# A change to a kernel

A Trainium2 kernel in raw Bass. Each change is traced through the code before it is run; then its result is given, and at the end why.

## The inputs

From the reference program:

~~~python
D_MODEL = 1024
BATCH = 1
SEQ = 1024
DEPTH = 1
CHUNK = 64
Q_BLOCK = 128
NORM_EPS = 1e-6
GDN_HEADS = 4
GDN_HEAD_DIM = 128
GDN_WIDTH = GDN_HEADS * GDN_HEAD_DIM
CONV_WIDTH = 4
MLA_HEADS = 8
MLA_NOPE_DIM = 64
MLA_ROPE_DIM = 32
MLA_V_DIM = 64
MLA_Q_RANK = 256
MLA_KV_RANK = 128
MLA_WIDTH = MLA_HEADS * MLA_V_DIM
ROPE_THETA = 10000.0
MIX_WIDTH = GDN_WIDTH + MLA_WIDTH
D_FF = 4 * D_MODEL
IN_SIZES = (GDN_WIDTH, GDN_WIDTH, GDN_WIDTH, GDN_WIDTH, GDN_HEADS, GDN_HEADS,
            MLA_Q_RANK, MLA_KV_RANK, MLA_ROPE_DIM)
IN_WIDTH = 4 * GDN_WIDTH + 2 * GDN_HEADS + MLA_Q_RANK + MLA_KV_RANK + MLA_ROPE_DIM
CONV_WIDTH_2 = 512
CONV_GROUPS = 8
CONV_TAPS = 3
N_HEADS = 8
HEAD_DIM = 64
ATTN_WIDTH = N_HEADS * HEAD_DIM
D_FF_2 = 4 * D_MODEL
N_MOD = 6
EPS = 1e-6
IN_COLS = 3 * CONV_WIDTH_2 + 3 * ATTN_WIDTH + 2 * D_MODEL
_drawn_inputs = setup_inputs
def setup_inputs(seed=0):
    out = dict(first_inputs(seed))
    for name, value in second_inputs(seed + 1).items():
        if name != "x":
            out[name + "_2"] = value
    return out
def setup_inputs(seed=0):
    import zlib
    import numpy as np
    out = dict(_drawn_inputs(seed))
    spreads = {}
    factors = {'q_norm': 3.555,
     'b_ada_2': 5.437,
     'g_post_mix_2': 4.236,
     'g_pre_mlp_2': 4.196,
     'g_post_mlp_2': 4.137}
    for name, (base, spread) in spreads.items():
        noise = np.random.default_rng([zlib.crc32(name.encode()), seed]).standard_normal(out[name].shape)
        drawn = base * np.exp(spread * noise) if base else spread * noise
        out[name] = __import__('jax').numpy.asarray(drawn.astype(out[name].dtype))
    for name, factor in factors.items():
        out[name] = (out[name] * factor).astype(out[name].dtype)
    return out
~~~

## The kernel

This version passes the check below. Parts that the changes do not touch are left out, as marked.

~~~python
import math
from contextlib import ExitStack
import concourse.bass as bass
import numpy as np
from concourse import mybir
F32 = mybir.dt.float32
F32R = mybir.dt.float32r
I32 = mybir.dt.int32
ALU = mybir.AluOpType
ACT = mybir.ActivationFunctionType
AX_X = mybir.AxisListType.X
P = 128
# ... lines 13 to 19 left out
GDN_HEADS = 4
CHUNK = 64
# ... lines 22 to 42 left out
SB_DIM = 64
# ... lines 44 to 85 left out
DOWN_ORDER = (1, 2, 5, 6, 3, 7, 4)
DOWN_GROUP = {1: 0, 2: 0, 6: 0, 5: 1, 3: 1, 7: 1, 4: 1}
DOWN_TOTAL = 7 * FFN_CHUNKS
# ... lines 89 to 95 stand in the diff
    "mid_stored": ("consts_in", 16), "hid_early_stored": ("pos_in", 16), "up_raw_in0": ("vec_in", 160), "up_raw_in1": ("mla_w_in", 640),
    "x_added": ("wu_done", 16), "hid_stored0": ("w_kv_in", 16), "hid_stored1": ("gdn_vec_in", 48),
    "y_stored": ("x1_stored", 128), "in_raw0": ("ada_in0", 384), "in_raw1": ("ada_in1", 384),
    "in_prod": ("z_prod", 32), "in_copied": ("y_done", 40), "in_out": ("t_done", 32), "in_hi": ("t0_done", 8), "in_lo": ("state_done", 16),
    "in_sum": ("zt_prod", 40), "in_gated": ("lat_feat_done", 6), "it_hi": ("lat_sq_done", 16), "it_lo": ("mla_rope_done", 8),
# ... lines 101 to 121 left out
SB_AT_SLOTS = 6
# ... lines 123 to 196 left out
GDN_BLOCKS = 2 * GDN_HEADS // 2
# ... lines 198 to 200 left out
def gdn_half(g):
    return slice(g * CHUNK, (g + 1) * CHUNK)
# ... lines 203 to 205 left out
MLA_BANKS = (1, 3, 1, 3, 7, 7)
MLA_FIRST_BANKS = (7, 0, 1, 2, 3, 6)
# ... lines 208 to 224 left out
ROUND = 1.5 * 2.0 ** 23
PI_BELOW = 3.1415925
# ... lines 227 to 240 stand in the diff
V_CONV2 = V_GPREMLP2 + KD
N_VEC = V_CONV2 + CONV2_TAPS * (CONV2 // P)
N_BADA = N_MOD * KD
N_VEC2 = N_BADA + KD
def constants():
    c = np.zeros((P, N_CONST), np.float32)
    r, k = np.arange(P)[:, None], np.arange(P)[None, :]
    same = r // CHUNK == k // CHUNK
    c[:, C_ID:C_ID + P] = r == k
    c[:, C_ONES:C_ONES + P] = 1.0
# ... lines 251 to 260 stand in the diff
    c[:, C_FREQ] = np.tile(freq, 8)
    c[0:2 * ROPE, C_SIGN] = 1.0
    c[2 * ROPE:P, C_SIGN] = np.tile(np.repeat([-1.0, 1.0], ROPE // 2), 2)
    c[0:2 * ROPE, C_QUARTER] = 0.25
    c[0:2 * ROPE, C_QUARTER_ANGLE] = 0.25 * TWO_PI
    return c
class Ring:
    SLOTS = 4
    def __init__(self, sem, total, raws, his, los, after=None):
# ... lines 270 to 294 left out
    def split(self, pool, n0, trips, j, width=1024):
# ... lines 296 to 302 left out
        pool.tensor_tensor(self.lo[s][:, 0:width], self.raw[r][:, 0:width], self.hi[s][:, 0:width].bitcast(F32),
                           ALU.subtract).then_inc(self.split_done, 1)
    def split_high(self, act, j):
        r, s = j % self.nraw, j % self.nslab
        act.wait_ge(self.raw_full[r], self.fills[r] * 16 + 16 * (j // self.nraw) + 16)
        act.copy(self.hi[s][:], self.raw[r][:]).then_inc(self.hi_done, 1)
    def split_low(self, dve, j):
        r, s = j % self.nraw, j % self.nslab
        dve.wait_ge(self.hi_done, self.base + j + 1)
        dve.tensor_tensor(self.lo[s][:], self.raw[r][:], self.hi[s][:].bitcast(F32), ALU.subtract).then_inc(self.split_done, 1)
# ... lines 313 to 319 left out
    def link(self, ins):
        ins.then_inc(self.s, 1)
        self.n += 1
        self.eng.wait_ge(self.s, self.base + self.n)
# ... lines 324 to 329 left out
def two_blocks(nc, d, out):
    ctx = ExitStack()
    with ctx:
        sems = {}
        def sem(name):
            first = LATER[name][0] if name in LATER else name
            if first not in sems:
                sems[first] = ctx.enter_context(nc.semaphore(first))
            return sems[first]
        SB0 = 16512
        def sb(name, kb, shape, dt=F32):
            t = nc.alloc_sbuf_tensor_at(name, list(shape), dt, offset=SB0 + int(kb * 1024))
            return t
        consts = sb("consts", 0, [P, N_CONST])
# ... lines 344 to 409 left out
        g_blk = sb("g_by_block", 198, [P, 6, NT, GDN_BLOCKS])
# ... lines 411 to 415 left out
        def head_tile(name, kb):
            return sb(name, kb, [P, GDN_HEADS, P])
        def tile_pair(name, kb):
            return [head_tile(f"{name}{a}", kb + 2 * a) for a in range(2)]
        def blocks(name, kb):
# ... lines 421 to 430 stand in the diff
            return (t_home(i), t_home(i - 1) if i else 1)[n % 2]
        state = tile_pair("state", 115)
        v_n = sb("v_new", 119, [P, 2, P])
        s_dec, o_s, o_sq, o_n = (head_tile(n, kb) for n, kb in (
            ("state_dec", 187), ("o_tok", 192), ("o_sq", 194), ("o_normed", 196)))
        e_last = sb("exp_g_last", 204.5, [P, NT, 2, GDN_HEADS])
        o_ss = sb("o_ss", 189, [P, GDN_BLOCKS])
        o_ms = sb("o_ms", 189.03125, [P, GDN_BLOCKS])
        o_rstd = sb("o_rstd", 189.0625, [P, GDN_BLOCKS])
        up_raw = [sb(f"up_raw{s}", kb, [P, KD, 2 * P]) for s, kb in enumerate((9, 65))]
# ... lines 441 to 485 left out
        ps = ctx.enter_context(nc.psum_tensor("ps", [P, 8, HALF], F32))
# ... lines 487 to 604 left out
        def _(sp):
# ... lines 606 to 612 left out
            sp.dma_start(consts[:], d["consts"]).then_inc(sem("consts_in"), 16)
# ... lines 614 to 672 left out
            def ffn_loads(run, ring, up, down):
# ... lines 674 to 695 left out
                for u in range(FFN_STEPS):
# ... lines 697 to 699 left out
                    if u + 2 < FFN_STEPS:
                        sp.wait_ge(sem("up_lo_done"), FROM["up_lo_done"] + n0 + UP_READY[u, 4])
# ... lines 702 to 718 left out
                sp.wait_ge(sem("up_lo_done"), FROM["up_lo_done"] + n0 + UP_READY[last - 1, 4])
# ... lines 720 to 818 left out
        def _(pool):
# ... lines 820 to 860 left out
                                        ALU.mult, ALU.add))
            expo = half_neg[:, 0:NT * GDN_HEADS].rearrange("p (t h) -> p t h", h=GDN_HEADS)
# ... lines 863 to 874 stand in the diff
                pool.wait_ge(sem("state_done"), 4 * i + k + 1)
                pool.tensor_tensor(s_dec[:], state[c][:], e_last[:, 2 * i + a, c, :].unsqueeze(2).broadcast_to([P, GDN_HEADS, P]),
                                   ALU.mult).then_inc(sem("s_dec_done"), 1)
            def gdn_out_rstd(i, a):
                pool.wait_ge(sem("o_ss_done"), 2 * i + a + 2)
# ... lines 880 to 883 left out
            def gdn_pair(i):
                last = i == GDN_PAIRS - 1
                if i == 0:
                    gdn_levels(i, 1)
                gdn_levels(i, 2)
# ... lines 889 to 895 stand in the diff
                            pool.tensor_tensor(e_d[i % 2][a][:], e_d[i % 2][a][:], each_block(C_CSUM64), ALU.mult)\
                                .then_inc(sem("p_decay_done"), 1)
# ... lines 898 to 940 left out
        def _(pe):
# ... lines 942 to 1011 left out
            pe.wait_ge(sem("lat_done"), NT)
# ... lines 1013 to 1036 left out
            decay_sum(2, C_CHUNK, slice(0, P)).then_inc(sem("cumsum_prod"), 1)
# ... lines 1038 to 1040 left out
            decay_sum(3, C_ONES, slice(CHUNK, P)).then_inc(sem("cumsum_prod"), 1)
# ... lines 1042 to 1158 left out
            def tile_cols(i, a):
                return slice((2 * i + a) * P, (2 * i + a + 1) * P)
            def chunk_cols(i, a, c):
                return slice((2 * i + a) * P + c * CHUNK, (2 * i + a) * P + (c + 1) * CHUNK)
            def block_products(bank, lhs, rhs, width, signal):
                for h, c, g in gdn_blocks():
                    n = 2 * h + c
# ... lines 1166 to 1171 stand in the diff
                    pe.wait_ge(sem("g_scales_done"), 2)
                elif i and a == 0:
                    pe.wait_ge(sem("gdn_turn_read"), 6 * i - 6)
                elif i:
                    pe.wait_ge(sem("a_t_done"), 2 * i + 1)
                for h in range(2):
                    for g in range(2):
                        la = g_la[:, t, 2 * g + h:2 * g + h + 1].broadcast_to([P, CHUNK])
                        pe.matmul(ps[gdn_half(g), b, (2 + h) * P:(3 + h) * P], la, consts[:, C_CSUM:C_CSUM + P],
                                  start=True, stop=True)
                k = lambda h, c, rows, n: qkv[:, GDN_HEADS + h, chunk_cols(i, a, c)]
                block_products(b, k, k, CHUNK, "kk_prod")
            def gdn_first_turn(i, a):
# ... lines 1185 to 1192 stand in the diff
                pe.wait_ge(sem("wu_done"), 4 * i + 2 * a + 2)
                for h in range(2):
                    for g in range(2):
                        mm = pe.matmul(ps[gdn_half(g), 5, h * P:(h + 1) * P], w_t[a][:, 2 * g + h, c * CHUNK:(c + 1) * CHUNK],
                                       state[c][:, 2 * g + h, :], start=True, stop=True)
                mm.then_inc(sem("ws_prod"), 1)
                for h in range(2):
                    for g in range(2):
                        mm = pe.matmul(ps[gdn_half(g), 6, (2 + h) * P:(3 + h) * P], qkv[:, 2 * g + h, chunk_cols(i, a, c)],
# ... lines 1202 to 1222 left out
            def gdn_turns(i, a):
# ... lines 1224 to 1238 left out
                elif i < GDN_PAIRS - 1:
                    pe.wait_ge(sem("a_t_done"), 2 * i + 4)
                block_products(4, lambda h, c, rows, n: qkv[:, GDN_HEADS + h, chunk_cols(i, a, c)],
                               lambda h, c, rows, n: ident, P, "gdn_turned")
            def gdn_pair(i):
# ... lines 1244 to 1246 left out
                for n in range(1, len(LEVELS)):
                    old, f_old, last = t_slot(i, n - 1), (n - 1 + i) % 2, n == len(LEVELS) - 1
# ... lines 1249 to 1261 stand in the diff
                        gdn_prepare(i + 1, n // 2)
                    elif last:
# ... lines 1264 to 1274 stand in the diff
                gdn_turns(i, 1)
                for a in range(2):
                    pe.wait_ge(sem("t_last_done"), 2 * i + a + 1)
# ... lines 1278 to 1280 left out
                    elif more:
                        pe.wait_ge(sem("t0_done"), 2 * i + 4)
                    for c in range(2):
# ... lines 1284 to 1292 stand in the diff
            for a in range(2):
                gdn_first_turn(0, a)
            def out_tile(ring, m, t, a_hi, a_lo):
                half, c, j = m // 8, m // 4 % 2, m % 4
                hi, lo = ring.hi[m % ring.nslab], ring.lo[m % ring.nslab]
                for k in (2 * j, 2 * j + 1):
                    o, w = ps[:, 4 * c + t, :], slice(k % 2 * HALF, (k % 2 + 1) * HALF)
                    a = slice((4 * half + t) * P, (4 * half + t + 1) * P)
# ... lines 1301 to 1344 left out
            def ffn(run, pre):
# ... lines 1346 to 1358 left out
                def up_ready(u, p):
                    pe.wait_ge(sem("up_lo_done"), FROM["up_lo_done"] + n0 + UP_READY[u, p])
# ... lines 1361 to 1500 left out
            def sb_scores(i, u, f):
# ... lines 1502 to 1511 left out
                for h in range(2):
                    rows = slice(h * SB_DIM, (h + 1) * SB_DIM)
                    pe.matmul(ps[:, 2 * (q % 2) + h, 0:w], qf[rows, t * P:(t + 1) * P],
                              kf[rows, f * HALF:f * HALF + w], start=True, stop=True).then_inc(sem("sb_scores"), 1)
# ... lines 1516 to 1528 left out
            def sb_outputs(i, u):
# ... lines 1530 to 1533 left out
                for b in range(t + 1):
                    for h in range(2):
                        at = sb_at[sb_turns(2 * u + h)[b // 4] % SB_AT_SLOTS]
# ... lines 1537 to 1604 left out
        def _(act):
# ... lines 1606 to 1622 left out
            def norm_full(tag, h, hi, scale=None, bias=None, nk=KD, ks=None):
                for k in ks or range(nk):
                    n = h * nk + k
                    bank = ps[:, turn_bank(tag, h, k), :]
# ... lines 1627 to 1634 left out
            for h, tiles in enumerate((EARLY, LATE)):
# ... lines 1636 to 1638 left out
                if h == 0:
                    act.wait_ge(sem("vec_turned"), 1)
                    act.copy(vec[:], ps[:, 4, 0:N_VEC]).then_inc(sem("vec_cols_done"), 1)
                    act.copy(vec2[:], ps[:, 4, 256:256 + N_VEC2]).then_inc(sem("vec_cols_done"), 1)
# ... lines 1643 to 1652 left out
            for t in range(NT):
# ... lines 1654 to 1657 left out
                act.copy(lat[:, t, 0:TAIL_W], ps[:, t, 0:TAIL_W]).then_inc(sem("lat_done"), 1)
            for t in range(NT):
                act.wait_ge(sem("lat_done"), t + 1)
# ... lines 1661 to 1675 left out
            def conv_panel(i, j):
# ... lines 1677 to 1683 left out
                act.copy(xpad[:, CONV_W - 1 + HALF:], ps[:, b + 1, :]).then_inc(sem("conv_in_done"), 1)
# ... lines 1685 to 1709 left out
            act.copy(g_cum[:].rearrange("p t h -> p (t h)"), ps[:, 7, n_gh:2 * n_gh]).then_inc(sem("cumsum_done"), 1)
            act.copy(g_tot[:].rearrange("p t h -> p (t h)"), ps[:, 7, 2 * n_gh:3 * n_gh]).then_inc(sem("cumsum_done"), 1)
# ... lines 1712 to 1736 left out
            def mla_probs_out(i, s):
                for n, g in enumerate(sb_groups(s)):
# ... lines 1739 to 1742 left out
                    act.copy(probs_t[g % 4][:, 0:w], ps[:, 4 + g % 2, 0:w]).then_inc(sem("mla_pt_done"), 1)
            def mla_out(i, half):
                act.wait_ge(sem("mla_pv"), NT * i + 4 * half + 4)
                act.copy(o_f[:, i, half * HALF:(half + 1) * HALF], ps[:, 6, :]).then_inc(sem("mla_o_copied"), 1)
# ... lines 1747 to 1760 left out
            for t, b in enumerate(V_BANKS):
                act.wait_ge(sem("v_prod"), t + 1)
                act.copy(v_t[:, t, :, :].rearrange("p h e -> p (h e)"), ps[:, b, :]).then_inc(sem("v_done"), 1)
# ... lines 1764 to 1770 left out
            def gdn_squares(i, a):
                act.wait_ge(sem("o_taken"), 2 * i + a + 2)
                act.wait_ge(sem("o_ss_done"), 2 * i + a + 1)
                for n in range(GDN_BLOCKS):
                    ins = act.activation(o_sq[:, n, :], o_s[:, n, :], ACT.Square, accum_out=o_ss[:, n:n + 1])
# ... lines 1776 to 1781 stand in the diff
                act.wait_ge(sem("o_taken"), 2 * i + a)
                for h in range(2):
# ... lines 1784 to 1787 left out
            def gdn_decay(i, a):
                b, e = GDN_FIRST_BANKS[a] if i == 0 else 4, e_d[i % 2][a]
                act.wait_ge(sem("kk_prod"), 2 * i + a + 2)
                for n in range(GDN_BLOCKS):
                    ins = act.activation(e[:, n, :], block_bank(b, 1)[:, n, :], ACT.Relu,
                                         bias=g_blk[:, G_CUM, 2 * i + a, n:n + 1], scale=-1.0)
                ins.then_inc(sem("decay_arg_done"), 1)
                act.wait_ge(sem("decay_arg_done"), 2 * i + a + 1)
# ... lines 1796 to 1802 stand in the diff
                    if i and n < len(LEVELS) - 1:
# ... lines 1804 to 1810 stand in the diff
                        gdn_decay(i + 1, n // 2)
                if more:
# ... lines 1813 to 1816 left out
                for a in range(2):
                    act.wait_ge(sem("wu_prod"), 4 * i + 2 * a + 1)
                    act.copy(w_t[a][:].rearrange("p (g h) t -> p g (h t)", g=2), ps[:, 2:4, 0:2 * P]).then_inc(sem("wu_done"), 1)
                    act.wait_ge(sem("wu_prod"), 4 * i + 2 * a + 2)
                    act.copy(gdn_flat(u_s[a]), ps[:, a, :]).then_inc(sem("wu_done"), 1)
# ... lines 1822 to 1828 left out
            def mla_hi(i):
                act.copy(mixt_hi[:, GDN_HEADS + i, :], o_f[:, i, :]).then_inc(sem("mla_o_copied"), 1)
# ... lines 1831 to 1843 left out
            def up_hi_part(run, ring, u, p):
# ... lines 1845 to 1849 left out
                else:
                    act.wait_ge(sem("up_sum_done"), FROM["up_sum_done"] + 4 * FFN_STEPS * run + SUM_AT[u, {5: 1, 6: 2, 7: 3, 3: 4}[p]])
                act.copy(up_hi[slot][:], up_source(u, p)).then_inc(sem("up_hi_done"), 1)
            def t_values(run, pre, h, ks, scale, bias):
                for k in ks:
                    bank = ps[:, turn_bank(pre, h, k), :]
# ... lines 1856 to 1865 left out
            def t_hi_part(run, pre, h, p):
# ... lines 1867 to 1872 left out
                act.copy(t_operand(p, 0, h, t_ops, act_hi), src).then_inc(sem("t_hi_done"), 1)
            def out_projection(ring, run, post, pre, scale, bias=None):
                def take(half, c, t):
# ... lines 1876 to 1879 left out
                    act.copy(acc[:, 4 * half + t, c * HALF:(c + 1) * HALF], ps[:, 4 * c + t, :]).then_inc(sem("mixed_done"), 1)
                def early_copy(n, p):
                    act.wait_ge(sem("early_prod"), FROM["early_prod"] + 7 * run + UP_EARLY.index(p) + 1)
                    bank = ps[:, up_bank(0, p), 0:256]
                    if p == 4:
                        act.activation(up_temp[:, 6, 768:], bank, ACT.Relu).then_inc(sem("early_copied"), 1)
                        act.wait_ge(sem("early_copied"), FROM["early_copied"] + 4 * run + 4)
                        act.activation(up_temp[:, 6, 768:], up_temp[:, 6, 768:], ACT.Square).then_inc(sem("early_squared"), 1)
                    else:
                        act.copy(up_temp[:, 4 + n, HALF:768], bank).then_inc(sem("early_copied"), 1)
# ... lines 1890 to 1939 left out
                act.wait_ge(sem("early_squared"), FROM["early_squared"] + run + 1)
# ... lines 1941 to 1950 left out
            def ffn_up(run, ring, pre):
                n0, c0, o0 = UP_TOTAL * run, 4 * FFN_STEPS * run, 3 * FFN_STEPS * run
                def store(u):
                    act.wait_ge(sem("up_squared"), FROM["up_squared"] + FFN_STEPS * run + u + 1)
# ... lines 1955 to 1959 left out
                def copy(u, p):
                    n = COPY_AT[u, p]
                    bank = ps[:, up_bank(u, p), :]
                    cols = slice(0 if u else 256, HALF)
                    act.wait_ge(sem("up_prod"), FROM["up_prod"] + n0 + UP_AT[u, p] + 1)
                    if p == 4:
                        if u >= 2:
                            hid_stored(act, run, u - 2)
                        to = hid_cols(u, 1, 0) if u else up_hid[0][:, 1, HALF:HALF + 256]
                        src = bank.rearrange("p (h c) -> p h c", h=2) if u else bank[:, cols]
                        act.activation(to, src, ACT.Relu).then_inc(sem("up_copied"), 1)
                        act.wait_ge(sem("up_copied"), FROM["up_copied"] + c0 + n)
                        act.activation(to, to, ACT.Square).then_inc(sem("up_squared"), 1)
                    else:
                        if u >= 2:
                            act.wait_ge(sem("up_out"), FROM["up_out"] + o0 + OUT_AT[u - 2, {1: 2, 6: 3, 7: 5}[p]])
                        act.copy(up_part[u % 2][p][:, cols], bank[:, cols]).then_inc(sem("up_copied"), 1)
# ... lines 1977 to 1983 left out
                for n, (u, p) in enumerate(UP_ORDER):
# ... lines 1985 to 1992 left out
                    if run == 0:
                        for m in ada_step_tile(u, p):
                            scale_ada(m)
                        if (u, p) == (FFN_STEPS - 1, 7):
                            act.wait_ge(sem("ada_used"), ADA_TILES + 2)
                            act.copy(mod[:], ps[:, 6, 0:ADA_TILES]).then_inc(sem("ada_read"), 1)
                store(FFN_STEPS - 1)
            def down_hi(run, i):
# ... lines 2001 to 2011 left out
                act.copy(down_ops[i % 2]["s_hi"], down_a[a]).then_inc(sem("down_hi"), 1)
# ... lines 2013 to 2016 left out
                act.copy(down_ops[i % 2]["t_hi"], down_b[b]).then_inc(sem("down_hi"), 1)
# ... lines 2018 to 2058 left out
            def it_hi(h, p):
                act.wait_ge(sem("it_sum"), FROM["it_sum"] + IN_T_AT[h, p])
                act.copy(t_operand(p, 0, h, t_ops, act_hi), t_operand(p, 1, h, t_sums, act_lo_f)).then_inc(sem("it_hi"), 1)
            def in_high(n):
# ... lines 2063 to 2068 left out
                act.copy(up_hi[n % UP_SLOTS][:], in_source(u, p)).then_inc(sem("in_hi"), 1)
            def v2_take(h):
                for t in range(4 * h, 4 * h + 4):
# ... lines 2072 to 2075 left out
                    act.copy(v2_out[h][:, t % 4, :], ps[:, t % 4 if h else 4 + t, :]).then_inc(sem("v2_done"), 1)
# ... lines 2077 to 2092 left out
            def in_copy(u, p):
                bank = ps[:, in_bank(u, p), :]
                act.wait_ge(sem("in_prod"), FROM["in_prod"] + IN_AT[u, p] + 1)
                if p == 4:
                    in_hid_free(act, u)
                    func = ACT.Sigmoid if u >= IN_GATES else ACT.Copy
                    act.activation(hid_cols(u, 1, 0), bank.rearrange("p (h c) -> p h c", h=2), func).then_inc(sem("in_copied"), 1)
                else:
                    if u >= 2:
                        act.wait_ge(sem("in_out"), FROM["in_out"] + IN_OUT_AT[u - 2, {1: 2, 6: 3, 7: 5}[p]])
                    act.copy(up_part[u % 2][p][:], bank).then_inc(sem("in_copied"), 1)
# ... lines 2104 to 2143 left out
            def sb_weights_out(i, s):
                for n, g in enumerate(sb_turns(s)):
# ... lines 2146 to 2149 left out
                    act.copy(sb_at[g % SB_AT_SLOTS][:, 0:w], ps[:, SB_TURN_BANKS[g % 2], 0:w]).then_inc(sem("sb_at_done"), 1)
# ... lines 2151 to 2155 left out
            def o2_high(i):
                act.wait_ge(sem("sb_o_done"), 2 * i + 4)
                act.copy(o2_hi[i][:], o2[:, i, :]).then_inc(sem("o2_hi_done"), 1)
            def sb_step(step):
# ... lines 2160 to 2170 left out
                if 5 <= step < 5 + CONV2_PANELS:
                    c = step - 5
                    act.wait_ge(sem("y_in"), FROM["y_in"] + 16)
                    act.copy(y_hi[:, c, :], y_in[:, c, :]).then_inc(sem("c2_hi_done"), 1)
# ... lines 2175 to 2180 left out
            def merged_high(k):
                act.wait_ge(sem("m_done"), k + 1)
                act.copy(act_hi[:, k, :], merged[:, k, :]).then_inc(sem("merged_hi_done"), 1)
# ... lines 2184 to 2200 left out
        def _(dve):
            ch = Chain(dve, sem("dve_chain"))
            def norm_split(tag, h, hi, lo, gain=None, nk=KD, ks=None):
                cols = slice(h * HALF, (h + 1) * HALF)
                for k in ks or range(nk):
                    n = h * nk + k
                    bank, upper = ps[:, turn_bank(tag, h, k), :], hi[:, k, cols].bitcast(F32)
# ... lines 2208 to 2253 left out
            dve.wait_ge(sem("lat_done"), NT)
# ... lines 2255 to 2323 left out
            dve.tensor_tensor(g_ekd[:], g_tot[:], g_cum[:], ALU.subtract).then_inc(sem("g_tail_done"), 1)
# ... lines 2325 to 2328 left out
            def mla_rotate(i, n):
                cols = slice(n * HALF, (n + 1) * HALF)
                bank = ps[:, MLA_BANKS[2 + n] if i else MLA_FIRST_BANKS[2 + n], :]
# ... lines 2332 to 2400 left out
            def by_head(cols):
                return cols.unsqueeze(2).broadcast_to([P, GDN_HEADS, P])
            def each_head(mask):
                return consts[:, mask:mask + P].unsqueeze(1).broadcast_to([P, GDN_HEADS, P])
            def bank(n):
                return ps[:, n, :].rearrange("p (h t) -> p h t", h=GDN_HEADS)
            def by_block(scale, t, n=P):
                return g_blk[:, scale, t, :].unsqueeze(2).broadcast_to([P, GDN_BLOCKS, n])
            def each_block(mask):
# ... lines 2410 to 2425 stand in the diff
                dve.tensor_tensor(v_n[:], u_s[a][:, c::2, :], ps[:, 5, 0:2 * P].rearrange("p (h e) -> p h e", h=2), ALU.subtract)\
                    .then_inc(sem("v_new_done"), 1)
            def gdn_new_state(i, k):
                dve.wait_ge(sem("ds_prod"), 4 * i + k + 1)
                dve.wait_ge(sem("s_dec_done"), 4 * i + k + 1)
# ... lines 2431 to 2433 left out
            def gdn_take_out(i, a):
                dve.wait_ge(sem("o_prod"), 2 * i + a + 1)
                dve.wait_ge(sem("o_inter_done"), 4 * i + 2 * a + 2)
                dve.tensor_tensor(o_s[:], bank(7), o_i[a][:], ALU.add).then_inc(sem("o_taken"), 1)
# ... lines 2438 to 2449 left out
            def gdn_scaled(i, a):
                t = 2 * i + a
                dve.wait_ge(sem("gdn_turned"), 6 * i + 3 * a + 1)
                dve.tensor_tensor(v_b[a][:], bank(5), by_block(G_CV, t), ALU.mult).then_inc(sem("gdn_turn_read"), 1)
                dve.wait_ge(sem("gdn_turned"), 6 * i + 3 * a + 2)
                dve.wait_ge(sem("p_decay_done"), t + 1)
                dve.tensor_tensor(p_t[a][:], block_bank(6), e_d[i % 2][a][:], ALU.mult).then_inc(sem("gdn_turn_read"), 1)
                dve.wait_ge(sem("gdn_turned"), 6 * i + 3 * a + 3)
                dve.tensor_tensor(k_w[a][:], bank(4), by_block(G_EG, t), ALU.mult)
                dve.tensor_tensor(k_d[a][:], bank(4), by_block(G_CD, t), ALU.mult).then_inc(sem("gdn_turn_read"), 1)
            def gdn_pair(i):
# ... lines 2461 to 2463 left out
                for n in range(1, len(LEVELS)):
                    old, new, f_new, last = t_slot(i, n - 1), t_slot(i, n), (n + i) % 2, n == len(LEVELS) - 1
                    if i and not last:
                        gdn_new_values(i - 1, n - 1)
                    if more and n in (2, 4):
                        gdn_system(i + 1, n // 2 - 1)
# ... lines 2470 to 2484 stand in the diff
                    if i and n == 2:
                        gdn_take_out(i - 1, 0)
                    if i and n == 4:
# ... lines 2488 to 2493 stand in the diff
            for i in range(GDN_PAIRS):
                gdn_pair(i)
# ... lines 2496 to 2530 left out
            def up_low(run, u, p):
# ... lines 2532 to 2534 left out
                dve.tensor_tensor(up_lo[slot][:], up_source(u, p), up_hi[slot][:].bitcast(F32), ALU.subtract)\
                    .then_inc(sem("up_lo_done"), 1)
            def up_add(run, ring, u, s):
# ... lines 2538 to 2545 left out
                elif s == 2:
                    dve.wait_ge(sem("up_sum_done"), FROM["up_sum_done"] + s0 + SUM_AT[u, 1])
# ... lines 2548 to 2550 left out
                else:
                    dve.wait_ge(sem("up_sum_done"), FROM["up_sum_done"] + s0 + SUM_AT[u, 2])
                    ins = dve.tensor_tensor(to[:], up_block(u, 0, 1), up_sum2[:], ALU.subtract)
                ins.then_inc(sem("up_sum_done"), 1)
# ... lines 2555 to 2560 left out
            def t_total(run, pre, h, p):
# ... lines 2562 to 2570 left out
                dve.tensor_tensor(added(p), x, y, ALU.subtract).then_inc(sem("t_sum_done"), 1)
# ... lines 2572 to 2644 left out
            def ffn_up(run, ring):
# ... lines 2646 to 2650 left out
                def output(u, p):
# ... lines 2652 to 2657 left out
                    bank, part_t = ps[:, up_bank(u, first), :], up_part[u % 2][part]
                    if u:
                        h = hid_cols(u, j, q)
                        bank, other = (x.rearrange("p (h c) -> p h c", h=2) for x in (bank, part_t[:]))
                    else:
                        h, bank, other = up_hid[0][:, j, HALF + 256 * q:HALF + 256 * (q + 1)], bank[:, 256:], part_t[:, 256:]
# ... lines 2664 to 2666 left out
                    dve.tensor_tensor(h, bank, other, ALU.add).then_inc(sem("up_out"), 1)
# ... lines 2668 to 2698 left out
            def down_t(run, c, s):
# ... lines 2700 to 2705 left out
                dve.tensor_tensor(down_b[out], down_b[x], down_b[y], ALU.subtract).then_inc(sem("down_t_sum"), 1)
# ... lines 2707 to 2822 left out
            def it_low(h, p):
                dve.wait_ge(sem("it_hi"), FROM["it_hi"] + IN_T_AT[h, p])
                dve.tensor_tensor(t_operand(p, 1, h, t_ops, act_lo), t_operand(p, 1, h, t_sums, act_lo_f),
                                  t_operand(p, 0, h, t_ops, act_hi).bitcast(F32), ALU.subtract).then_inc(sem("it_lo"), 1)
# ... lines 2827 to 2871 left out
            def in_output(u, p):
# ... lines 2873 to 2876 left out
                bank, other = (x.rearrange("p (h c) -> p h c", h=2) for x in (ps[:, in_bank(u, p), :], up_part[u % 2][part][:]))
                dve.tensor_tensor(hid_cols(u, j, q), bank, other, ALU.add).then_inc(sem("in_out"), 1)
# ... lines 2879 to 2938 left out
            def o2_low(i):
                dve.wait_ge(sem("o2_hi_done"), i + 1)
                dve.tensor_tensor(o2_lo[:, i, :], o2[:, i, :], o2_hi[i][:].bitcast(F32), ALU.subtract).then_inc(sem("o2_split"), 1)
            def sb_step(step):
# ... lines 2943 to 2953 left out
                if 5 <= step < 5 + CONV2_PANELS:
                    c = step - 5
                    dve.wait_ge(sem("c2_hi_done"), c + 1)
                    dve.tensor_tensor(y_lo[:, c, :], y_in[:, c, :], y_hi[:, c, :].bitcast(F32), ALU.subtract).then_inc(sem("c2_split"), 1)
# ... lines 2958 to 2965 left out
            def gate_diag(run):
                col = mod[:, (2 + 3 * run) * KD:(3 + 3 * run) * KD]
                dve.tensor_tensor(diag[:], consts[:, C_ID:C_ID + P].unsqueeze(1).broadcast_to([P, KD, P]),
                                  col.unsqueeze(2).broadcast_to([P, KD, P]), ALU.mult).then_inc(sem("gate_diag_done"), 1)
# ... lines 2970 to 3009 left out
~~~

## The check

Each version is built for the chip and then run in the instruction-level simulator with its race detector on. The run must end, and the outputs must be finite and agree with the reference within bounds. A version can fail by a data race, a semaphore race, a deadlock, NaN or inf, wrong values, a read of memory that it has not written, or a refusal by the build. The simulator fills memory that was never written with NaN and refuses most reads of bytes that still belong to an earlier tile.

## Change 1, to the kernel above

~~~diff
--- before.py
+++ after.py
@@ -89,7 +89,7 @@
 LATER = {
     "up_prod": ("mla_scores", 64), "down_done": ("mla_turned", 96), "early_prod": ("mla_pv", 32), "up_hi_done": ("mla_exp_done", 66),
     "down_hi": ("mla_pt_done", 96), "up_copied": ("conv_tanh_done", 12), "early_copied": ("decay_done", 8), "t_hi_done": ("o_inter_done", 16),
-    "up_squared": ("o_ss_done", 9), "early_squared": ("lat_done", 8), "up_lo_done": ("s_dec_done", 15), "up_sum_done": ("level_done", 40),
+    "up_squared": ("o_ss_done", 9), "early_squared": ("lat_done", 8), "up_lo_done": ("s_dec_done", 15), "up_sum_done": ("level_done", 32),
     "down_t_lo": ("o_rstd_done", 8), "down_t_sum": ("p_decay_done", 8), "up_out": ("v_new_done", 16), "up_hid": ("gdn_turn_read", 24),
     "early_out": ("a_t_done", 8), "early_hid": ("tr0_done", 8), "t_lo_done": ("t_last_done", 8), "t_sum_done": ("mla_max_done", 65),
     "down_s_lo": ("gdn_out_done", 8), "down_s_sum": ("o_taken", 9), "down_taken": ("conv_silu_done", 12), "ada_scaled": ("tail_prod", 7),
@@ -227,14 +227,16 @@
 C_ID, C_ONES, C_CSUM, C_STRICT, C_CHUNK = 0, 128, 256, 384, 512
 LEVELS = (1, 2, 4, 8, 16, 32)
 C_LEVEL = 640
-C_ID64 = C_LEVEL + CHUNK * len(LEVELS)
-C_CSUM64 = C_ID64 + CHUNK
+SUB = 32
+C_ID32 = C_LEVEL + SUB * (len(LEVELS) - 1)
+C_CSUM64 = C_ID32 + SUB
 C_KEYCAP = C_CSUM64 + CHUNK
 C_FREQ = C_KEYCAP + P
 C_SIGN = C_FREQ + 1
 C_QUARTER = C_SIGN + 1
 C_QUARTER_ANGLE = C_QUARTER + 1
-N_CONST = C_QUARTER_ANGLE + 1
+C_FIRST, C_SECOND, C_FIRST_NEG = [C_QUARTER_ANGLE + 1 + n for n in range(3)]
+N_CONST = C_FIRST_NEG + 1
 V_MIXPRE, V_FFNPRE, V_QN, V_KVN, V_CONV = 0, 8, 16, 18, 19
 V_GPREMIX2 = V_CONV + CONV_W * GDN_PANELS
 V_GPREMLP2 = V_GPREMIX2 + KD
@@ -251,10 +253,12 @@
     c[:, C_CSUM:C_CSUM + P] = same & (r <= k)
     c[:, C_STRICT:C_STRICT + P] = same & (k < r)
     c[:, C_CHUNK:C_CHUNK + P] = same
-    for n, s in enumerate(LEVELS):
-        c[:, C_LEVEL + n * CHUNK:C_LEVEL + (n + 1) * CHUNK] = ((k[:, :CHUNK] // s) % 2 == 1) & (r % CHUNK // s == k[:, :CHUNK] // s - 1)
+    for n, s in enumerate(LEVELS[:-1]):
+        c[:, C_LEVEL + n * SUB:C_LEVEL + (n + 1) * SUB] = ((k[:, :SUB] // s) % 2 == 1) & (r % SUB // s == k[:, :SUB] // s - 1)
+    c[:, C_FIRST], c[:, C_SECOND] = r[:, 0] // SUB % 2 == 0, r[:, 0] // SUB % 2 == 1
+    c[:, C_FIRST_NEG] = -c[:, C_FIRST]
     c[:, C_KEYCAP:C_KEYCAP + P] = np.where(k < r, 0.0, SB_MASKED)
-    c[:, C_ID64:C_ID64 + CHUNK] = r % CHUNK == k[:, :CHUNK]
+    c[:, C_ID32:C_ID32 + SUB] = r % SUB == k[:, :SUB]
     c[:, C_CSUM64:C_CSUM64 + CHUNK] = r % CHUNK <= k[:, :CHUNK]
     j = np.arange(ROPE // 2)
     freq = (ROPE_THETA ** (-2.0 * j / ROPE)).astype(np.float32)
@@ -421,10 +425,13 @@
             return [sb(f"{name}{a}", kb + a, [P, GDN_BLOCKS, CHUNK]) for a in range(2)]
         k_w, v_b, u_s, w_t, k_d, o_i = (tile_pair(n, kb) for n, kb in (
             ("k_w", 25), ("v_b", 29), ("u", 41), ("w_T", 45), ("k_dec", 49), ("o_inter", 53)))
-        e_d, a_t, m_s, t_f = ([blocks(f"{n}{x}_", kb + 2 * x) for x in range(2)]
-                              for n, kb in (("decay", 89), ("a_T", 93), ("a_level", 97), ("t_inv", 101)))
-        t_r = [blocks(f"t_inv_T{x}_", 105 + 2 * x) for x in range(3)]
-        y_s, p_t = blocks("level_y", 111), blocks("p_T", 113)
+        def diagonals(name, kb):
+            return [sb(f"{name}{a}", kb + a / 2, [P, GDN_BLOCKS, SUB]) for a in range(2)]
+        e_d, a_t = ([blocks(f"{n}{x}_", kb + 2 * x) for x in range(2)] for n, kb in (("decay", 89), ("a_T", 93)))
+        a_d, m_s, t_f = ([diagonals(f"{n}{x}_", kb + x) for x in range(2)] for n, kb in (("a_diag", 97), ("a_level", 99), ("t_inv", 101)))
+        t_r = [diagonals(f"t_inv_T{x}_", 103 + x) for x in range(3)]
+        y_s = [sb(f"level_y{a}", 106 + 0.75 * a, [P, GDN_BLOCKS + 1, SUB]) for a in range(2)]
+        t_all, p_t = blocks("t_inv_T_all", 108), blocks("p_T", 113)
         def t_home(i):
             return (0, 2, 1)[i % 3]
         def t_slot(i, n):
@@ -863,12 +870,14 @@
             pool.tensor_tensor(g_rk[:], g_rk[:], expo, ALU.pow).then_inc(sem("qk_norm_done"), 1)
             def each_block(mask):
                 return consts[:, mask:mask + CHUNK].unsqueeze(1).broadcast_to([P, GDN_BLOCKS, CHUNK])
+            def each_diagonal(mask):
+                return consts[:, mask:mask + SUB].unsqueeze(1).broadcast_to([P, GDN_BLOCKS, SUB])
             def gdn_levels(i, n):
                 for a in range(2):
                     if i or n >= 3:
                         pool.wait_ge(sem("y_prod"), 10 * i + (2 * (n - 3) + a + 1))
-                    pool.wait_ge(sem("a_t_done"), 2 * i + a + 1)
-                    pool.tensor_tensor(m_s[(n + i) % 2][a][:], a_t[i % 2][a][:], each_block(C_LEVEL + n * CHUNK), ALU.mult)\
+                    pool.wait_ge(sem("tr0_done"), 2 * i + a + 1)
+                    pool.tensor_tensor(m_s[(n + i) % 2][a][:], a_d[i % 2][a][:], each_diagonal(C_LEVEL + n * SUB), ALU.mult)\
                         .then_inc(sem("level_done"), 1)
             def gdn_decayed_state(i, k):
                 a, c = k // 2, k % 2
@@ -889,7 +898,7 @@
                 for n in range(1, 5):
                     if i:
                         gdn_decayed_state(i - 1, n - 1)
-                    if n >= 2:
+                    if 2 <= n < 4:
                         gdn_levels(i, n + 1)
                     if n == 1:
                         for a in range(2):
@@ -1166,6 +1175,18 @@
                     mm = pe.matmul(ps[gdn_half(g), bank, n * width:(n + 1) * width], lhs(2 * g + h, c, gdn_half(g), n),
                                    rhs(2 * g + h, c, gdn_half(g), n), start=True, stop=True)
                 mm.then_inc(sem(signal), 1)
+            def diagonal_products(bank, lhs, rhs, signal):
+                for n in range(GDN_BLOCKS):
+                    for q in range(P // SUB):
+                        rows = slice(q * SUB, (q + 1) * SUB)
+                        mm = pe.matmul(ps[rows, bank, n * SUB:(n + 1) * SUB], lhs(rows, n), rhs(rows, n), start=True, stop=True)
+                mm.then_inc(sem(signal), 1)
+            def corner_products(bank, lhs, rhs, second, signal):
+                for n in range(GDN_BLOCKS):
+                    for g in range(2):
+                        rows = slice(g * CHUNK + second * SUB, g * CHUNK + (second + 1) * SUB)
+                        mm = pe.matmul(ps[gdn_half(g), bank, n * SUB:(n + 1) * SUB], lhs(rows, n), rhs(rows, n), start=True, stop=True)
+                mm.then_inc(sem(signal), 1)
             def gdn_prepare(i, a):
                 b, t = GDN_FIRST_BANKS[a] if i == 0 else 4, 2 * i + a
                 if i == 0 and a == 0:
@@ -1185,8 +1206,8 @@
                 pe.wait_ge(sem("tr0_done"), 2 * i + a + 1)
                 if i:
                     pe.wait_ge(sem("t_done"), 8 * i - 2 + a + 1)
-                block_products(2 + a, lambda h, c, rows, n: t_r[t_slot(i, 0)][a][rows, n, :],
-                               lambda h, c, rows, n: consts[rows, C_ID64:C_ID64 + CHUNK], CHUNK, "t0_turned")
+                diagonal_products(2 + a, lambda rows, n: t_r[t_slot(i, 0)][a][rows, n, :],
+                                  lambda rows, n: consts[rows, C_ID32:C_ID32 + SUB], "t0_turned")
             def gdn_state_products(i, k):
                 a, c = k // 2, k % 2
                 pe.wait_ge(sem("state_done"), 4 * i + k + 1)
@@ -1249,13 +1270,17 @@
                     if i and not last:
                         gdn_state_products(i - 1, n - 1)
                     for a in range(2):
-                        pe.wait_ge(sem("level_done"), 10 * i + (2 * (n - 1) + a + 1))
+                        if not last:
+                            pe.wait_ge(sem("level_done"), 8 * i + (2 * (n - 1) + a + 1))
                         if n == 1:
                             pe.wait_ge(sem("t0_done"), 2 * i + a + 1)
                         else:
                             pe.wait_ge(sem("t_done"), 8 * i + (2 * (n - 2) + a + 1))
-                        block_products(a, lambda h, c, rows, b: m_s[(n + i) % 2][a][rows, b, :],
-                                       lambda h, c, rows, b: t_f[f_old][a][rows, b, :], CHUNK, "y_prod")
+                        if last:
+                            corner_products(a, lambda rows, b: a_t[i % 2][a][rows, b, :], lambda rows, b: t_f[f_old][a][rows, b, :], 0, "y_prod")
+                        else:
+                            diagonal_products(a, lambda rows, b: m_s[(n + i) % 2][a][rows, b, :],
+                                              lambda rows, b: t_f[f_old][a][rows, b, :], "y_prod")
                     if i and not last:
                         gdn_state_update(i - 1, n - 1)
                     if more and n in (1, 3):
@@ -1264,11 +1289,12 @@
                         gdn_turns(i, 0)
                     for a in range(2):
                         pe.wait_ge(sem("y_done"), 10 * i + (2 * (n - 1) + a + 1))
-                        block_products(a, lambda h, c, rows, b: y_s[a][rows, b, :],
-                                       lambda h, c, rows, b: t_r[old][a][rows, b, :], CHUNK, "zt_prod")
-                        if not last:
-                            block_products(2 + a, lambda h, c, rows, b: t_r[old][a][rows, b, :],
-                                           lambda h, c, rows, b: y_s[a][rows, b, :], CHUNK, "z_prod")
+                        if last:
+                            corner_products(a, lambda rows, b: y_s[a][rows, b:b + 2, :].rearrange("p b t -> p (b t)"),
+                                            lambda rows, b: t_r[old][a][rows, b, :], 1, "zt_prod")
+                        else:
+                            diagonal_products(a, lambda rows, b: y_s[a][rows, b, :], lambda rows, b: t_r[old][a][rows, b, :], "zt_prod")
+                            diagonal_products(2 + a, lambda rows, b: t_r[old][a][rows, b, :], lambda rows, b: y_s[a][rows, b, :], "z_prod")
                 if more:
                     for a in range(2):
                         gdn_first_turn(i + 1, a)
@@ -1284,9 +1310,9 @@
                         for h in range(2):
                             for g in range(2):
                                 mm = pe.matmul(ps[:, 2 + g, h * P + c * CHUNK:h * P + (c + 1) * CHUNK], k_w[a][gdn_half(g), 2 * h + c, :],
-                                               t_r[t_slot(i, 5)][a][gdn_half(g), 2 * h + c, :], start=True, stop=True)
+                                               t_all[a][gdn_half(g), 2 * h + c, :], start=True, stop=True)
                     mm.then_inc(sem("wu_prod"), 1)
-                    block_products(a, lambda h, c, rows, b: t_r[t_slot(i, 5)][a][rows, b, :],
+                    block_products(a, lambda h, c, rows, b: t_all[a][rows, b, :],
                                    lambda h, c, rows, b: v_b[a][rows, b, :], P, "wu_prod")
             for a in range(2):
                 gdn_prepare(0, a)
@@ -1776,6 +1802,8 @@
                 ins.then_inc(sem("o_ss_done"), 1)
             def block_bank(b, half=0):
                 return ps[:, b, 2 * P * half:2 * P * (half + 1)].rearrange("p (n t) -> p n t", n=GDN_BLOCKS)
+            def diagonal_bank(b):
+                return ps[:, b, 0:GDN_BLOCKS * SUB].rearrange("p (n t) -> p n t", n=GDN_BLOCKS)
             def gdn_inter(i, k):
                 a, c = k // 2, k % 2
                 act.wait_ge(sem("qs_prod"), 4 * i + k + 1)
@@ -1796,7 +1824,7 @@
                 act.activation(e[:], e[:], ACT.Exp, scale=-1.0).then_inc(sem("decay_done"), 1)
             def gdn_first(i, a):
                 act.wait_ge(sem("t0_turned"), 2 * i + a + 1)
-                act.copy(t_f[i % 2][a][:], block_bank(2 + a)).then_inc(sem("t0_done"), 1)
+                act.copy(t_f[i % 2][a][:], diagonal_bank(2 + a)).then_inc(sem("t0_done"), 1)
             def gdn_pair(i):
                 more = i < GDN_PAIRS - 1
                 for n in range(1, len(LEVELS)):
@@ -1804,7 +1832,7 @@
                         gdn_inter(i - 1, n - 1)
                     for a in range(2):
                         act.wait_ge(sem("y_prod"), 10 * i + (2 * (n - 1) + a + 1))
-                        act.copy(y_s[a][:], block_bank(a)).then_inc(sem("y_done"), 1)
+                        act.copy(y_s[a][:, 0:GDN_BLOCKS, :], diagonal_bank(a)).then_inc(sem("y_done"), 1)
                     if i and n == 3:
                         gdn_squares(i - 1, 0)
                     if more and n in (1, 3):
@@ -2410,16 +2438,24 @@
                 return consts[:, mask:mask + CHUNK].unsqueeze(1).broadcast_to([P, GDN_BLOCKS, CHUNK])
             def block_bank(b, half=0):
                 return ps[:, b, 2 * P * half:2 * P * (half + 1)].rearrange("p (n t) -> p n t", n=GDN_BLOCKS)
+            def diagonal_bank(b):
+                return ps[:, b, 0:GDN_BLOCKS * SUB].rearrange("p (n t) -> p n t", n=GDN_BLOCKS)
+            def each_diagonal(mask):
+                return consts[:, mask:mask + SUB].unsqueeze(1).broadcast_to([P, GDN_BLOCKS, SUB])
+            def row_half(mask):
+                return consts[:, mask:mask + 1]
             def gdn_system(i, a):
-                e, at, tr = e_d[i % 2][a], a_t[i % 2][a], t_r[t_slot(i, 0)][a]
+                e, at, tr, ad = e_d[i % 2][a], a_t[i % 2][a], t_r[t_slot(i, 0)][a], a_d[i % 2][a]
                 b = GDN_FIRST_BANKS[a] if i == 0 else 4
                 dve.wait_ge(sem("decay_done"), 2 * i + a + 1)
                 ch.link(dve.tensor_tensor(e[:], e[:], by_block(G_KEY, 2 * i + a, CHUNK), ALU.mult))
                 dve.wait_ge(sem("kk_prod"), 2 * i + a + 2)
                 dve.tensor_tensor(at[:], block_bank(b), e[:], ALU.mult).then_inc(sem("a_t_done"), 1)
                 dve.wait_ge(sem("a_t_done"), 2 * i + a + 1)
-                ch.link(dve.tensor_tensor(tr[:], at[:], each_block(C_LEVEL), ALU.mult))
-                dve.tensor_tensor(tr[:], each_block(C_ID64), tr[:], ALU.subtract).then_inc(sem("tr0_done"), 1)
+                ch.link(dve.tensor_scalar(ad[:], at[:, :, SUB:CHUNK], row_half(C_SECOND), None, ALU.mult))
+                ch.link(dve.scalar_tensor_tensor(ad[:], at[:, :, 0:SUB], row_half(C_FIRST), ad[:], ALU.mult, ALU.add))
+                ch.link(dve.tensor_tensor(tr[:], ad[:], each_diagonal(C_LEVEL), ALU.mult))
+                dve.tensor_tensor(tr[:], each_diagonal(C_ID32), tr[:], ALU.subtract).then_inc(sem("tr0_done"), 1)
             def gdn_new_values(i, k):
                 a, c = k // 2, k % 2
                 dve.wait_ge(sem("ws_prod"), 4 * i + k + 1)
@@ -2470,15 +2506,19 @@
                     if i >= 2 and n == 1:
                         gdn_out(i - 2, 1)
                     if last:
+                        for a in range(2):
+                            dve.tensor_scalar(t_all[a][:, :, 0:SUB], t_r[old][a][:], row_half(C_FIRST), None, ALU.mult)
+                            ch.link(dve.tensor_scalar(t_all[a][:, :, SUB:CHUNK], t_r[old][a][:], row_half(C_SECOND), None, ALU.mult))
                         gdn_scaled(i, 0)
                     for a in range(2):
                         dve.wait_ge(sem("zt_prod"), 10 * i + (2 * (n - 1) + a + 1))
-                        ins = dve.tensor_tensor(t_r[new][a][:], t_r[old][a][:], block_bank(a), ALU.subtract)
                         if last:
-                            ins.then_inc(sem("t_last_done"), 1)
+                            dve.scalar_tensor_tensor(t_all[a][:, :, SUB:CHUNK], diagonal_bank(a), row_half(C_FIRST_NEG),
+                                                     t_all[a][:, :, SUB:CHUNK], ALU.mult, ALU.add).then_inc(sem("t_last_done"), 1)
                         else:
+                            dve.tensor_tensor(t_r[new][a][:], t_r[old][a][:], diagonal_bank(a), ALU.subtract)
                             dve.wait_ge(sem("z_prod"), 8 * i + (2 * (n - 1) + a + 1))
-                            dve.tensor_tensor(t_f[f_new][a][:], t_f[1 - f_new][a][:], block_bank(2 + a), ALU.subtract)\
+                            dve.tensor_tensor(t_f[f_new][a][:], t_f[1 - f_new][a][:], diagonal_bank(2 + a), ALU.subtract)\
                                 .then_inc(sem("t_done"), 1)
                             if a == 0 and i:
                                 gdn_new_state(i - 1, n - 1)
@@ -2488,6 +2528,8 @@
                         gdn_out(i - 1, 0)
                         gdn_take_out(i - 1, 1)
                 gdn_scaled(i, 1)
+            for a in range(2):
+                dve.memset(y_s[a][:, GDN_BLOCKS:, :], 0.0)
             dve.memset(state[0][:], 0.0).then_inc(sem("state_done"), 1)
             for a in range(2):
                 gdn_system(0, a)
~~~

### Trace

1. Hunks in order.
- `LATER`: `up_sum_done` now starts at 32 on `level_done`, was 40.
- Constants: five 32-wide level masks, `C_ID32`, and `C_FIRST`, `C_SECOND`, `C_FIRST_NEG`.
- Allocation: `a_d`, `m_s`, `t_f`, `t_r` become 32-wide. `y_s` gets five blocks. `t_all` is new at 108.
- Pool: masks from `a_d`, waits `tr0_done`, and level 5 is dropped.
- PE: `diagonal_products` and `corner_products` on banks 0 to 3. The last level waits on no `level_done`. The `wu_prod` products read `t_all`.
- ACT: copies 128 columns of a bank.
- DVE: `gdn_system` fills `a_d`. The last level builds `t_all`. `y_s` block 4 is memset.

2. Constant columns: `C_ID32` = 640+160 = 800, `C_CSUM64` 832, `C_KEYCAP` 896, `C_FREQ` 1024, `C_FIRST` 1028, `N_CONST` 1031. The old `N_CONST` was 1284, so `consts` shrinks. All three new columns are filled. Whether an unseen line still names `C_ID64` cannot be told.

3. Bytes: a diagonal tile is 4·32·4 = 512. `a_d` takes 97–99, `m_s` 99–101, `t_f` 101–103, `t_r` 103–106. `y_s` is 640 bytes each, at 106–106.625 and 106.75–107.375. `t_all` takes 108–110 and `p_t` stays at 113–115. None of these overlap.

4. Does the `level_done` arithmetic hold? Pool now issues levels 1 to 4 for two `a`, so 8 per pair and 32 over four pairs. PE waits `8 * i + (2 * (n - 1) + a + 1)`: pair 0, n=1 gives 1 and 2; pair 3, n=4, a=1 gives 32. `FROM` starts at 32. The line that issues level 1 of the next pair is left out. The counts agree.

5. `m_s` slot reuse: level 1 of pair i uses slot (1+i)%2 and waits for `y_prod` 10i-4+a+1, which is level 4 of pair i-1, the last reader of that slot. Level 2 waits for the level-5 corner product, which needs no `m_s`, so no cycle arises.

6. `a_d` is written under links before `tr0_done`, which Pool awaits. Its slot is rewritten two pairs later. By then DVE has passed `zt_prod` of the old pair, behind PE's `level_done` waits. `a_t` is read by PE at n=5, and `t_done` 8i+7 and 8i+8 come after `a_t_done`. Pool's in-place change of `e_d` follows `tr0_done`, later than the read by `at`. Closed.

7. Algebra of the last level. The first corner uses rows 0:32 of each chunk: K=32, M=64, N=32. Its lower output rows hold A21·T11. The second corner uses rows 32:64, and `y_s[rows, b:b+2]` gives M=64. Output rows 0:32 are (A21·T11)ᵀ·T22ᵀ, and rows 32:64 come from the next block and are multiplied by zero. For b=3, block 4 is the memset zero, hence finite. `t_all` gets T11ᵀ in the upper left, T22ᵀ in the lower right, the negated corner in the upper right and zeros in the lower left. The values are right.

8. PSUM: four row tiles write one bank in `diagonal_products`. Row tile q writes only quadrant q. The Trainium skill's PSUM page puts the measured collision at bank × quadrant, so the different row tiles stay apart. A corner product writes two quadrants per row tile, and the other `g` writes the other two. Between the two corners on bank `a`, the row tile changes from 0 to 32, but `y_done` stands between them. The start partitions used here, 0, 32, 64 and 96, are legal.

9. The memset of `y_s` block 4 has no increment of its own; `state_done` on the next DVE instruction and later increments follow it. Its bytes, 106.5 and 107.25 KiB, may have had an earlier owner in left-out lines; the printed lines do not decide that.

10. DVE read-after-write at the last level. At n=4 the branch issues
`dve.tensor_tensor(t_r[new][a][:], t_r[old][a][:], diagonal_bank(a), ALU.subtract)` with no increment. Then come `wait_ge(z_prod)` and the `t_f` instruction with `t_done`. At n=5 the first new instruction is
`dve.tensor_scalar(t_all[a][:, :, 0:SUB], t_r[old][a][:], ...)`, where `old` is the slot just written. Which wait shows that write complete?

11. Trip i=0. The DVE stream at n=4 is: `gdn_system(1, 1)`; wait `zt_prod` 7; write `t_r[new][0]`; wait `z_prod` 7; write `t_f[0]`, `t_done` 7; wait `zt_prod` 8; write `t_r[new][1]`; wait `z_prod` 8; write `t_f[1]`, `t_done` 8. The calls under `if i` are skipped. At n=5 `more and n in (2, 4)` is false, so `t_all[0]` is read from `t_r[old][0]` next. PE issues `zt_prod` 7, 8 and `z_prod` 7, 8 after `y_done`, from level-3 operands. None of them depends on the level-4 `t_r`. `t_done` 7 would cover it, but DVE does not wait on it here.

12. In the old code the same slot was first read after `wait_ge(zt_prod, 10*i+9)`. That came through `y_prod`, which PE issues only after `t_done` 8i+7. The old order was therefore closed by a semaphore, and the new read runs ahead of that wait. The `ch.link` on the second `tensor_scalar` comes after the reads for a=0, so it covers only a=1 and the later in-place update.

13. Does queue order suffice? The Trainium skill's VectorE page says that the drain does not make a same-engine read-after-write safe, though one intervening op hid it on silicon. Three DVE ops lie between here, so real values may be right. The kernel still guards such pairs with semaphores: `a_t_done` is awaited by its own engine, and links surround `ad` and `tr`. An ordering check that goes by semaphores finds nothing between write and read.

14. Remaining: `t_all` of pair i-1 is read by the W/U products before PE reaches level 1 of pair i, so its rewrite at n=5 is ordered. The added links raise `dve_chain` by 16 and 8; its later use is in left-out lines.

15. Forecast: counts, layout and algebra hold. The fault met first is the unguarded DVE read of `t_r[old][0]` at pair 0, n=5, present on every schedule. A race report is expected; a pass remains possible if in-order distance on the engine is accepted.

Verdict before the run: it fails with a data race (chance of passing: 32 in 100).

### Result

The version failed with a data race.

~~~text
RaceCondition: Single-core race (core 0)
READ(t_inv_T0_0_183) without proper synchronization with prior op WRITE(t_inv_T0_0_183) which is DVE instruction #434, but this READ is only synchronized with DVE instructions through #432.
Prior Instruction I-23514 : DVE TensorTensor wait:S[zt_prod]>=7 out=[dt.float32@t_inv_T0_0_183_set:[[128, 128], [1, 128]]] in=[dt.float32@t_inv_T1_0_185_set:[[128, 128], [1, 128]], dt.float32@ps_set:[[4096, 128], [1, 128]]] op=AluOpType.subtract 
Current Instruction I-23521 : DVE TensorScalarPtr out=[dt.float32@t_inv_T_all0_191_set:[[256, 128], [64, 4], [1, 32]]] in=[dt.float32@t_inv_T0_0_183_set:[[128, 128], [1, 128]], dt.float32@consts_49_set+1028:[[1031, 128], [1, 1]]] op0=AluOpType.mult reverse0=False op1=AluOpType.bypass reverse1=False apply_transpose=False is_tensor_scalar_addr=False is_scalar_tensor_tensor=False is_tensor_tensor_scan=False negate_second_output=False 
~~~

## Trying a fix

Steps 10 to 12 found it. DVE instruction #434 is the level-4 write of `t_r[new][0]`, tile `t_inv_T0_0_183`, behind `zt_prod` 7; I-23521 is the first `tensor_scalar` into `t_all[0]`, covered only through #432. A wait on `t_done` must precede those reads, for both `a`.

~~~diff
--- before.py
+++ after.py
@@ -2507,4 +2507,5 @@
                         gdn_out(i - 2, 1)
                     if last:
+                        dve.wait_ge(sem("t_done"), 8 * i + 8)
                         for a in range(2):
                             dve.tensor_scalar(t_all[a][:, :, 0:SUB], t_r[old][a][:], row_half(C_FIRST), None, ALU.mult)
~~~

Each pair raises `t_done` eight times, so `8 * i + 8` is the level-4 increment for a=1, issued by DVE after both `t_r[new][a]` writes and before the new wait. No other engine has to act after the wait is reached, so no deadlock arises, and no count changes. The remaining risk is a second fault hidden so far: the later use of `dve_chain`, the old owner of the `y_s` bytes, or values. A pass is likely. Chance of passing: 77 in 100.

The patched version read memory that it had not written, or went out of bounds.

~~~text
RuntimeError: Attempt to read data for sbuf tensor consts_49 (id: 6) accessed memory that's potentially conflicting with
  - ada_part1_242 (line 345, 
~~~

### A second try, on top of the first

The first fault is gone: the `t_done` wait is kept, and another fault that it hid now shows. The message says that a read of `consts_49` touched bytes conflicting with `ada_part1_242`; it is cut after "line 345," and names no column. Such an overlap passed before, so `ada_part1` likely lies over mask columns that are dead once the GDN part ends. Those ran from 640 to 1152, bytes 2560 to 4608. Change 1 shrank the masks and let `C_KEYCAP = C_CSUM64 + CHUNK` slide from 1152 to 896, bytes 3584 to 4096. `SB_MASKED` belongs to the later attention, so this block likely is what is read. A repair can keep the later-read columns at their old bytes. `C_KEYCAP` returns to 1152, and the three half columns, read only in the GDN part, go to 896.

~~~diff
--- before.py
+++ after.py
@@ -231,11 +231,11 @@
 C_ID32 = C_LEVEL + SUB * (len(LEVELS) - 1)
 C_CSUM64 = C_ID32 + SUB
-C_KEYCAP = C_CSUM64 + CHUNK
+C_FIRST, C_SECOND, C_FIRST_NEG = [C_CSUM64 + CHUNK + n for n in range(3)]
+C_KEYCAP = C_LEVEL + CHUNK * (len(LEVELS) + 2)
 C_FREQ = C_KEYCAP + P
 C_SIGN = C_FREQ + 1
 C_QUARTER = C_SIGN + 1
 C_QUARTER_ANGLE = C_QUARTER + 1
-C_FIRST, C_SECOND, C_FIRST_NEG = [C_QUARTER_ANGLE + 1 + n for n in range(3)]
-N_CONST = C_FIRST_NEG + 1
+N_CONST = C_QUARTER_ANGLE + 1
 V_MIXPRE, V_FFNPRE, V_QN, V_KVN, V_CONV = 0, 8, 16, 18, 19
 V_GPREMIX2 = V_CONV + CONV_W * GDN_PANELS
~~~

`C_KEYCAP` is 640 + 64·8 = 1152, `C_FREQ` 1280 and `N_CONST` 1284, as before change 1, so `consts` ends where it did and meets no new neighbour. The half columns 896 to 898 lie in the former mask span, between `C_CSUM64` and `C_KEYCAP`. The risk is that `ada_part1` is written before the last read of `C_FIRST_NEG` in pair 3, or that another hidden fault follows. Both weigh less than the restored layout. Chance of passing: 82 in 100.

The patched version passed the check.

The run confirms that both messages are gone with 32-wide levels and `t_all` kept; the patched version was not run on a chip. The wait cures the race, because both `t_done` increments come from DVE instructions that follow the writes. The first try asked for it for both `a`, but only the reads for a=0 needed it: for a=1 the `ch.link` of a=0 already stands between, as step 12 says. The column move ran only with it and rests on a guess at left-out lines about `ada_part1`. It gives up the smaller `consts`. `C_CSUM64` stays at 832, which this pass allows.

## Why change 1 failed

With no explicit drain between them, a DVE read after a DVE write needs a semaphore that follows from that write. The message applies this rule, and the Trainium skill's VectorE page agrees. Before the change, DVE first read this slot behind the level-5 `zt_prod` wait, and PE reached that product only after `t_done` 8i+7. That page also measured that one intervening DVE op removes the stale read. Three stand between here, so the measurement gives no sign of a stale value on a chip; no chip run was made.

The second fault has another rule: a constant must not slide into columns whose bytes another tile takes before the constant's last read. With `C_KEYCAP` and everything behind it back at their old columns, the read of `consts` no longer conflicts. The runs bear out that the column layout was at fault; which column was read, and where `ada_part1` lies, stays likely, because those lines are left out.

The trace in hindsight. The forecast of a data race was right, and steps 10 to 12 decided it. Step 13 rightly counted three intervening DVE ops.

The trace missed the second fault. Step 2 worked out that `C_KEYCAP` moves to 896, but did not ask which tiles later share bytes with `consts`, and step 3 compared only the GDN tiles with each other. Step 15 said that the layout holds; the second message showed that it did not.

The patched version keeps the `y_s` memset of step 9, the corner algebra of step 7 and the counts of step 4 unchanged, so its pass settles those doubts for the simulator. It also settles the use of `dve_chain` in step 14. `C_ID64` stays undefined in it, so its build answers the doubt of step 2.

To carry over. When a change adds a read of a tile on the engine that wrote it, earlier than the old first read, check that an explicit drain, or a wait that follows from that write's completion, stands between write and read. A wait on another engine's product counts only if that product was issued behind a wait that follows from the write, or from a later compute instruction or drain of the writing engine. When a change renumbers the columns of a shared table, check also when each column is last read and whether another tile takes over its new bytes before that.
